# A change to a kernel

A Trainium2 kernel in raw Bass. Each change is traced through the code before it is run; then its result is given, and at the end why.

## The inputs

From the reference program:

~~~python
D_MODEL = 2048
BATCH = 1
SEQ = 256
DEPTH = 1
D_HGRN = D_MODEL // 2
HGRN_HEAD_DIM = 128
HGRN_HEADS = D_HGRN // HGRN_HEAD_DIM
D_CONV = D_MODEL - D_HGRN
D_MIX = D_HGRN + D_CONV
CONV_WIDTH = 3
CHUNK = 64
D_FF = -(-8 * D_MODEL // (3 * 256)) * 256
EPS = 1e-6
SPLIT_SIZES = (D_HGRN, D_HGRN, D_HGRN, D_HGRN, D_HGRN, D_CONV, D_CONV, D_CONV)
D_IN_PROJ = sum(SPLIT_SIZES)
SPLIT_OFFSETS = [int(o) for o in np.cumsum(SPLIT_SIZES)[:-1]]
N_HEADS_MLA = 8
Q_LORA_RANK = 512
KV_LORA_RANK = 512
QK_NOPE_DIM = 128
QK_ROPE_DIM = 64
QK_HEAD_DIM = QK_NOPE_DIM + QK_ROPE_DIM
V_HEAD_DIM = 128
MLA_WIDTH = N_HEADS_MLA * V_HEAD_DIM
N_HEADS_SB = 8
SB_HEAD_DIM = 128
SB_WIDTH = N_HEADS_SB * SB_HEAD_DIM
D_FF_2 = -(-8 * D_MODEL // (3 * 256)) * 256
D_IN = Q_LORA_RANK + KV_LORA_RANK + QK_ROPE_DIM + 3 * SB_WIDTH + 2 * D_MODEL
Q_BLOCK = 128
ROPE_THETA = 10000.0
_drawn_inputs = setup_inputs
def setup_inputs(seed=0):
    out = dict(first_inputs(seed))
    for name, value in second_inputs(seed + 1).items():
        if name != "x":
            out[name + "_2"] = value
    return out
def setup_inputs(seed=0):
    import zlib
    import numpy as np
    out = dict(_drawn_inputs(seed))
    spreads = {}
    factors = {'hgrn_norm_w': 6.934,
     'ffn_norm_w': 4.356,
     'final_norm_w': 2.677,
     'g_norm1_2': 7.138,
     'g_norm2_2': 4.209,
     'g_q_latent_2': 8.0,
     'g_kv_latent_2': 8.0,
     'g_q_head_2': 8.0,
     'g_k_head_2': 8.0}
    for name, (base, spread) in spreads.items():
        noise = np.random.default_rng([zlib.crc32(name.encode()), seed]).standard_normal(out[name].shape)
        drawn = base * np.exp(spread * noise) if base else spread * noise
        out[name] = __import__('jax').numpy.asarray(drawn.astype(out[name].dtype))
    for name, factor in factors.items():
        out[name] = (out[name] * factor).astype(out[name].dtype)
    return out
~~~

## The kernel

This version passes the check below. Parts that the changes do not touch are left out, as marked.

~~~python
from contextlib import ExitStack
import numpy as np
import concourse.bass as bass
from concourse import mybir
F32 = mybir.dt.float32
F32R = mybir.dt.float32r
U8 = mybir.dt.uint8
ALU = mybir.AluOpType
ACT = mybir.ActivationFunctionType
AX_X = mybir.AxisListType.X
ds = bass.ds
P = 128
S = 256
TT = S // P
D = 2048
KT = D // P
NB = 512
CK = 2
# ... lines 19 to 21 left out
DH = 1024
HEADS = DH // P
FF = 5632
FKT = FF // P
GH_HEADS = 2
GROUPS = HEADS // GH_HEADS
GW = GH_HEADS * P
LEVELS = 7
NOPE, ROPE, VD = 128, 64, 128
QH = NOPE + ROPE
LAT = 512
C_PE, C_SB, C_GA = 2 * LAT, 2 * LAT + ROPE, 2 * LAT + ROPE + 3 * DH
# ... lines 34 to 58 stand in the diff
        (r > t).astype(np.float32),
        np.ones((P, P), np.float32),
        before, np.ones((P, P), np.float32), before,
        (r % 32 == t % 32).astype(np.float32),
    ], 1)
    causal = np.where(t <= r, 0.0, -1e30)
# ... lines 65 to 71 stand in the diff
class Count:
    def __init__(self, eng, sem):
        self.eng, self.sem, self.n, self.shift = eng, sem, 0, 0
    def done(self, ins):
        ins.then_inc(self.sem, 1)
        self.n += 1
        self.eng.wait_ge(self.sem, self.n + self.shift)
# ... lines 79 to 83 left out
def build_program(nc, a, out):
    V, A, T = nc.vector, nc.scalar, nc.tensor
    with ExitStack() as ctx:
        def sb(name, shape, dt=F32, stack=ctx):
            return stack.enter_context(nc.sbuf_tensor(name, shape, dt))
        def sem(name):
            return ctx.enter_context(nc.semaphore(name))
        ada = sb("ada", [P, ADA * 4])
        raw = sb("raw", [P, RING, CK, NB])
        hi = sb("hi", [P, RING, CK, NB], F32R)
        lo = sb("lo", [P, RING, CK, NB], F32R)
# ... lines 95 to 109 stand in the diff
            m_gk = sb("m_gk", [P, ROPE], stack=use)
        ada_acc = sb("ada_acc", [P, NB])
        bada = sb("bada", [P, ADA * 4])
        cact = sb("cact", [P, KT])
        small = sb("small", [P, 6, 32])
        mod = sb("mod", [P, KT])
        ident = plain[:, 0:P]
        after = plain[:, P:2 * P]
# ... lines 118 to 148 left out
        with ExitStack() as use:
            xn = sb("xn", [P, TT, D], stack=use)
            stage = sb("stage", [P, 2, CK, S], stack=use)
            with ExitStack() as inner:
                wrow = sb("wrow", [P, D], stack=inner)
            with ExitStack() as inner:
                ada_ring3 = sb("ada_ring3", [P, ADA_RING, CK, NB], stack=inner)
# ... lines 156 to 170 stand in the diff
            h_c = sb("h_c", [P, 4 * P], stack=use)
            h_o = sb("h_o", [P, 4 * P], stack=use)
            h_sq = sb("h_sq", [P, 4 * P], stack=use)
        with ExitStack() as use:
# ... lines 175 to 183 left out
        with ExitStack() as use:
# ... lines 185 to 213 left out
            y_b = sb("y_b", [P, HEADS, S], stack=use)
        with ExitStack() as use:
            acc = use.enter_context(nc.psum_tensor("acc", [P, 2, TT, NB], F32))
            tp = use.enter_context(nc.psum_tensor("tp", [P, 2, NB], F32))
# ... lines 218 to 224 stand in the diff
        s_piece = [sem(f"x_piece{j}") for j in range(4)]
        s_ident, s_gain = sem("ident_loaded"), sem("gain_loaded")
        raw_ready = [sem(f"raw_ready{k}") for k in range(RING)]
        hi_ready, lo_ready = sem("hi_ready"), sem("lo_ready")
        chunk_used = sem("chunk_used")
        acc_free = [sem("acc_free0"), sem("acc_free1")]
        ada_ready = [sem(f"ada_ready{k}") for k in range(ADA_RING)]
        ada_used, ada_summed, ada_col, ada_kept = sem("ada_used"), sem("ada_summed"), sem("ada_col"), sem("ada_kept")
# ... lines 233 to 245 left out
        CH, BL = {}, {}
# ... lines 247 to 258 left out
        def sp_chunk(sp, c, i, per, src, n=NB):
            if c >= RING or later(i):
                sp.wait_ge(lo_ready, i * per + c - RING + 1)
# ... lines 262 to 273 left out
        def pe_chunk(pe, c, i, per, into, kt, first, last, n=NB, left=(op_hi, op_lo), half=None):
# ... lines 275 to 294 left out
        def sp_pairs(sp, name, n, src, also=None):
# ... lines 296 to 415 left out
        def dve_operand(dve, cd, g0, n, kt0, only=None):
# ... lines 417 to 510 left out
        def dve_ada_at(dve, cd, n, ring, before=True):
# ... lines 512 to 517 left out
        def pe_ada_at(pe, n, before=True):
# ... lines 519 to 521 left out
        s_tr, s_cols, s_cact = sem("setup_transposed"), sem("setup_columns"), sem("setup_c")
        s_table = sem("tables_loaded")
# ... lines 524 to 560 left out
                row += 1
            pool.dma_start(rows[0:96, 1], a["b_ada_2"][0].rearrange("(m p) -> m p", p=P)).then_inc(s_const, 16)
# ... lines 563 to 569 stand in the diff
            T.transpose(aux[:, 0, 0:16], rows[0:16, 0], ident[0:16, 0:16]).then_inc(s_tr, 1)
        def pe_columns(pe):
            pe.wait_ge(s_const, 11 * 16)
            T.transpose(aux[:, 1, 0:C_END], rows[0:C_END, 0], ident[0:C_END, 0:C_END])
            T.transpose(aux[:, 0, P:P + 96], rows[0:96, 1], ident[0:96, 0:96]).then_inc(s_tr, 1)
        def act_start(act):
            act.dma_start(ident, a["k_plain"][:, 0:P]).then_inc(s_ident, 16)
# ... lines 577 to 579 left out
        def act_columns(act):
            act.wait_ge(s_tr, 2)
            A.activation(cact[:], aux[:, 1, C_C:C_C + KT], ACT.Silu).then_inc(s_cact, 1)
        def dve_start(dve):
            V.memset(small[:, 4, 0:1], 0.0).then_inc(s_zero, 1)
            dve.wait_ge(s_tr, 1)
            V.tensor_copy(cols[:, 0:16], aux[:, 0, 0:16]).then_inc(s_cols, 1)
        def dve_columns(dve):
# ... lines 588 to 599 stand in the diff
            return ins
        def act_in1_readout(act, b):
# ... lines 602 to 604 left out
            act_scaled(act, IN1[b][0], acc[:, b % 2], IN1[b][1]).then_inc(acc_free[b % 2], 1)
        def act_in1(act):
            for c in range(32):
                if c == 0:
                    act_chunk(act, CH["in1"], 0, 32)
                    act.wait_ge(s_cols, 1)
# ... lines 611 to 632 left out
        def dve_in1(dve, cd):
            for c in range(32):
# ... lines 635 to 645 left out
                if c == 12:
                    norm_end(dve, cd, 0)
# ... lines 648 to 655 stand in the diff
                    dve_ada(dve, cd, A_IN1, 0, ADA_AT[c - 16], ada_ring0)
                if c == 27:
# ... lines 658 to 664 stand in the diff
                    pe.wait_ge(s_first, 16)
                elif g % 2 == 0 or g == 1:
# ... lines 667 to 670 left out
            for b in range(4):
                if b >= 2:
                    pe.wait_ge(acc_free[b % 2], 1)
                for k in range(8):
                    if b == 0:
                        if 0 < k < 7:
                            operand(k + 1)
                        pe.wait_ge(op_ready, OG["h1"] + k + 1)
# ... lines 679 to 692 stand in the diff
        def sp_rec(sp):
            for g in range(GROUPS):
# ... lines 695 to 699 left out
        def act_rec_gates(act, g):
# ... lines 701 to 709 stand in the diff
            act.wait_ge(h_sem["abs"], g + 1)
            A.activation(h_g[:], h_g[:], ACT.Exp, scale=-1.0).then_inc(h_sem["exp"], 1)
            act.wait_ge(h_sem["exp"], g + 1)
            A.activation(h_g[:], h_g[:], ACT.Ln, bias=1.0).then_inc(h_sem["ln"], 1)
        def act_rec_keys(act, g):
            act.wait_ge(h_sem["k"], g * 2 + 1)
            A.activation(h_k[:], h_k[:], ACT.Exp, scale=-1.0).then_inc(h_sem["k"], 1)
        def act_rec_readout(act, n):
# ... lines 718 to 738 stand in the diff
                    act_chunk(act, rec_chunk(g, k), 0, 4 * RC)
                    if k == 1:
                        if g:
                            act_rec_readout(act, 3 * g - 1)
                        else:
# ... lines 744 to 751 stand in the diff
                        if k == 16:
# ... lines 753 to 761 left out
        def dve_rec_keys(dve, cd, g):
            if g == 0:
                dve.wait_ge(acc_free[0], 2)
            if g == 2:
                dve.wait_ge(h_sem["blk"], 4)
            cd.done(V.tensor_copy(h_q[:], PR(0, g)))
            dve.wait_ge(h_sem["ln"], g + 1)
            for t in range(TT):
                ins = V.scalar_tensor_tensor(out=h_k[:, t], in0=zz(g)[:, t], scalar=0.0, in1=h_g[:, t], op0=ALU.max, op1=ALU.add)
                if t == 0:
                    cd.done(ins)
# ... lines 773 to 797 stand in the diff
                cd.done(V.copy_predicated(h_a[:].rearrange("p (x n) -> p x n", x=4), mk, aux[:, s % 2].rearrange("p (x n) -> p x n", x=4)))
# ... lines 799 to 821 stand in the diff
            sq = h_sq[:].rearrange("p (x n) -> p x n", x=4)
            cd.done(V.tensor_tensor(sq, o_heads, o_heads, ALU.mult))
            cd.done(V.tensor_reduce(ss, sq, AX_X, ALU.add))
            cd.done(V.tensor_scalar(v, ss, 1.0 / P, EPS, ALU.mult, ALU.add))
            V.reciprocal(r, v).then_inc(h_sem["var"], 1)
        def dve_rec_y(dve, cd, g):
            v, y, tmp = (small[:, j, 0:4] for j in (1, 3, 4))
            dve.wait_ge(h_sem["root"], g + 1)
            cd.done(V.tensor_tensor(tmp, y, y, ALU.mult))
            cd.done(V.tensor_tensor(tmp, tmp, v, ALU.mult))
            cd.done(V.tensor_scalar(tmp, tmp, -0.5, 1.5, ALU.mult, ALU.add))
            cd.done(V.tensor_tensor(y, y, tmp, ALU.mult))
            cd.done(V.tensor_tensor(o_heads, o_heads, y.unsqueeze(2).to_broadcast([P, 4, P]), ALU.mult))
# ... lines 835 to 842 stand in the diff
                    dve_chunk(dve, rec_chunk(g, k), 0, 4 * RC)
# ... lines 844 to 848 left out
                    if k == 3:
# ... lines 850 to 865 stand in the diff
                        if k == 17:
# ... lines 867 to 926 stand in the diff
                    ins = T.matmul(aux[:, s % 2, x4 * P:(x4 + 1) * P], kd[:, x4 * P:(x4 + 1) * P],
# ... lines 928 to 934 stand in the diff
                    pe.wait_ge(h_sem["blk"], 5)
                if g == GROUPS - 1:
# ... lines 937 to 946 left out
            for g in range(GROUPS):
                last = g == GROUPS - 1
                pe.wait_ge(h_sem["k"], g * 2 + 2)
                if g:
                    pe.wait_ge(h_sem["copied"], g)
                transposed(g, 0)
                transposed(g, 1)
                for k in range(RC):
                    if k == 0:
                        if g:
                            pe.wait_ge(h_sem["blk"], 3 * g - 1)
                        else:
                            pe.wait_ge(acc_free[0], 2)
# ... lines 960 to 982 stand in the diff
                            pe_conv(pe, 1)
# ... lines 984 to 987 left out
        cv = {n: sem("conv_" + n) for n in ("u", "tr", "evac", "y", "zero")}
# ... lines 989 to 991 left out
        def conv_bank(m):
            return (tp if m < CV_HALF else aux)[:, m % 2]
        def pe_conv(pe, m):
# ... lines 995 to 1001 stand in the diff
            for j, src in enumerate((cc, cb)):
                for t in range(TT):
                    ins = T.transpose(conv_bank(m)[:, (2 * j + t) * P:(2 * j + t + 1) * P], src[:, t, m * P:(m + 1) * P], ident)
            ins.then_inc(cv["tr"], 1)
        def act_conv(act, m):
            if m == 0:
                act.wait_ge(cv["zero"], 1)
            act.wait_ge(cv["tr"], m + 1)
# ... lines 1010 to 1014 left out
        def dve_conv_input(dve, half):
            dve.wait_ge(h_sem["blk"], 9 if half == 0 else 11)
            c = slice(half * NB, (half + 1) * NB)
            V.tensor_tensor(cc[:, :, c], cc[:, :, c], ch[:, :, c], ALU.mult).then_inc(cv["u"], 1)
        def dve_conv(dve, cd, m):
# ... lines 1020 to 1027 left out
            V.tensor_tensor(l, y, h.bitcast(F32), ALU.subtract).then_inc(cv["y"], 1)
        WK = (4, 5, 0, 1, 2, 3, 6, 7)
        LEFT = (((op2_hi, op2_lo), 0), ((op2_hi, op2_lo), 2)) + tuple(((op_hi, op_lo), kt) for kt in (0, 2, 4, 6, 12, 14))
        def sp_out1(sp):
            for c in range(32):
                b, k = c // 8, c % 8
# ... lines 1034 to 1040 stand in the diff
            for c in range(32):
                if c == 3:
                    act_rec_readout(act, 3 * GROUPS - 1)
# ... lines 1044 to 1080 left out
        def pe_out1(pe, ahead):
# ... lines 1082 to 1084 left out
            for c in range(32):
# ... lines 1086 to 1088 left out
                        pe.wait_ge(h_sem["blk"], 3 * GROUPS - 1 + b)
# ... lines 1090 to 1098 left out
                left, kt = LEFT[k]
                pe_chunk(pe, CH["out1"] + c, 0, 32, acc[:, b % 2], kt, k == 0, k == 7, left=left)
                if c == 0:
                    pe.wait_ge(h_sem["copied"], GROUPS)
# ... lines 1103 to 1202 left out
        def dve_product(dve, n, i, roots=None):
# ... lines 1204 to 1207 left out
            if later(i):
                dve.wait_ge(f["tr"], i)
# ... lines 1210 to 1217 left out
            dve.sem_inc(acc_free[p1])
        def dve_turn(dve, n, i):
            V.transpose(f_g[:].rearrange("p t n -> p (t n)"), f_a[:].rearrange("p t n -> p (t n)")).then_inc(ff[n]["tr"], 1)
        def dve_gu(dve, cd, n, feed, roots=None, begun=None):
# ... lines 1222 to 1224 left out
            def pair(i, with_ada):
                if with_ada and not isinstance(i, int):
                    cd.enter(i, 1, 9)
                for m in range(2):
                    for k in range(8):
# ... lines 1230 to 1237 left out
                        if roots and not later(i) and m == 1 and k == 3:
                            norm_end(dve, cd, roots)
                            for t in range(TT):
                                dve.sem_inc(norm_ready)
# ... lines 1242 to 1244 left out
                            dve_turn(dve, n, i - 1)
                        if with_ada:
# ... lines 1247 to 1252 stand in the diff
        def pe_gu(pe, n, feed):
            name = f"gu{n}"
            def at(with_ada):
                def f(i, k):
                    if with_ada:
# ... lines 1258 to 1263 stand in the diff
                pe_ada(pe, A_DN1 - 1, 0)
        STEPS = 44
        DN1_ADA = 5 * 8
# ... lines 1267 to 1276 stand in the diff
        def sp_dn(sp, n, w):
            for j in range(STEPS):
# ... lines 1279 to 1307 left out
        def dve_dn(dve, cd, n, lo_done, readout, roots=None):
            f, c0 = ff[n], CH[f"dn{n}"]
            for j in range(STEPS):
                q, kc = dn_at(j)
                dve.wait_ge(f["sp"], j + 1)
                V.tensor_tensor(f_lo[:, j % 2], hid[:, 2 * kc:2 * kc + 2, :], f_hi[:, j % 2].bitcast(F32), ALU.subtract).then_inc(lo_done, 1)
# ... lines 1314 to 1430 left out
        C2 = CH["in2"]
        G_UP, G_SB, G_GATE, G_PP, G_OUT, G_END = (CH[n] - C2 for n in ("up", "in2b", "in2c", "pp", "out2", "gu2"))
# ... lines 1433 to 1503 left out
        yb_split = sem("stick_out_split")
# ... lines 1505 to 1508 left out
        added, tail = sem("added"), sem("last_scaled")
# ... lines 1510 to 1552 left out
        def act_fetch(act, g):
# ... lines 1554 to 1560 left out
            two = slice(2 * g, 2 * g + 2)
# ... lines 1562 to 1768 left out
        def dve_second(dve, cd, out_readout):
            merged = lambda g: dve_operand(dve, cd, OG["merged"], 8, 0, only=[g])
            after = dve_second_steps(dve, "in2", xw2)
            for G in range(G_END):
# ... lines 1773 to 1796 left out
                if G == G_UP + 6:
# ... lines 1798 to 1802 left out
                    dve_rope_sums(cd, m_kr[:].unsqueeze(2), 1).then_inc(ml["kp"], 1)
# ... lines 1804 to 1807 left out
                if G in (G_UP + 9, G_UP + 10):
                    t = G - G_UP - 9
                    dve.wait_ge(ml["sq"], 1)
                    V.tensor_reduce(small[:, 0, 8 * t:8 * t + 8], q_sq[:, t].rearrange("p (h n) -> p h n", h=HEADS), AX_X, ALU.add).then_inc(ml["sum"], 1)
# ... lines 1812 to 1814 left out
                if G == G_UP + 13:
                    dve_rope_sums(cd, qv[:, :, :, NOPE:QH], HEADS).then_inc(ml["q"], 1)
# ... lines 1817 to 1820 left out
                if G == G_SB + 2:
# ... lines 1822 to 1828 left out
                    dve.sem_inc(ml["root"])
                for g in range(GROUPS):
                    if 3 <= G - mla_at(g) <= 10:
# ... lines 1832 to 1837 stand in the diff
                        done2(dve, 23)
                    for k in (2 * (G - G_PP - 2), 2 * (G - G_PP - 2) + 1):
                        dve_split_to(cd, op_hi[:, HEADS + CK * k:HEADS + CK * k + CK], op_lo[:, HEADS + CK * k:HEADS + CK * k + CK],
                                     y_b[:, CK * k:CK * k + CK], yb_split)
                n = ENDS.get(G - 3)
                if n is not None and 24 <= n < 32:
# ... lines 1844 to 1846 left out
                    dve.wait_ge(acc_free[bank2(23)], freed2(23))
                    V.tensor_tensor(mine, mine, acc[:, p], ALU.mult).then_inc(acc_free[p], 1)
                    if half:
                        dve.wait_ge(acc_free[p], freed2(n))
                        dve.wait_ge(acc_free[bank2(n - 1)], freed2(n - 1))
                        V.tensor_tensor(gate_cols(j), gate_cols(j), mine, ALU.add).then_inc(gated, 1)
# ... lines 1853 to 1863 left out
        def pe_latent(pe, j):
# ... lines 1865 to 1872 left out
            ins.then_inc(lt["tr"], 1)
        def pe_key_rope(pe):
            pe.wait_ge(acc_free[bank2(2)], freed2(2))
# ... lines 1876 to 1878 left out
            ins.then_inc(lt["tr"], 1)
# ... lines 1880 to 1974 left out
        def pe_second(pe, h2):
            n = 0
            for G in range(G_END):
# ... lines 1978 to 1987 left out
                elif G < G_SB:
                    k = (G - G_UP) % 2
                    kt = CK * k + (0 if G - G_UP < 6 else 4)
                    pe.wait_ge(lt["split"], kt // 2 + 1)
# ... lines 1992 to 1995 left out
                elif G < G_OUT:
                    k = (G - G_PP) % 4
                    if (G - G_PP) % 8 < 4:
                        pe.wait_ge(ml["op"], GROUPS)
                        pe_chunk(pe, c, 0, 4, into, CK * (k % 2), k == 0, k == 3, left=(ya_hi[k // 2], ya_lo[k // 2]))
                    else:
                        pe.wait_ge(yb_split, k + 1)
# ... lines 2003 to 2016 left out
                for g in range(GROUPS):
                    if 0 <= G - mla_at(g) <= 7:
# ... lines 2019 to 2024 stand in the diff
                if G in (G_OUT - 2, G_OUT - 1):
# ... lines 2026 to 2031 left out
        def _(sp):
# ... lines 2033 to 2041 left out
            for j in range(3):
                sp.wait_ge(added, 5 + j + 1)
                sp.dma_start(out[0][:, j * NB:(j + 1) * NB].rearrange("(t p) n -> p t n", p=P), x[:, :, j * NB:(j + 1) * NB]).then_inc(s_out, 16)
            for t in range(TT):
                sp.wait_ge(added, 9 + t)
# ... lines 2047 to 2071 left out
        def _(dve):
# ... lines 2073 to 2081 left out
            def readout2(name, q0):
                def f(i, m):
# ... lines 2084 to 2092 left out
                    if j == 3:
                        for t in range(TT):
# ... lines 2095 to 2100 left out
                            V.tensor_tensor(x[:, t, c], x[:, t, c], gt_tmp[:, t], ALU.add).then_inc(added, 1)
                        dve.sem_inc(acc_free[p])
                        dve.wait_ge(added, q0 + j + TT)
                        return
                    V.tensor_tensor(gt_tmp[:], acc[:, p], gt_row[:, c].unsqueeze(1).to_broadcast([P, TT, NB]), ALU.mult).then_inc(acc_free[p], 1)
                    dve.wait_ge(acc_free[p], (BL[name] + j) // 2 + 1)
                    V.tensor_tensor(x[:, :, c], x[:, :, c], gt_tmp[:], ALU.add).then_inc(added, 1)
                    dve.wait_ge(added, q0 + j + 1)
# ... lines 2109 to 2122 left out
        def _(pe):
# ... lines 2124 to 2128 left out
            def ffn1_feed(k):
                if k < 7:
                    b = BL["out1"] + (k + 1) // 2
                    pe.wait_ge(acc_free[b % 2], b // 2 + 1)
# ... lines 2133 to 2139 left out
        def _(pool):
            pool_row_loads(pool)
            pool.wait_ge(chunk_used, CH["dn1"] + 8)
            pool.dma_start(wrow[:], a["final_norm_w"].unsqueeze(0).to_broadcast([P, D])).then_inc(s_row, 16)
            pool.wait_ge(op_ready, OG["h2"] + 8)
            pool.dma_start(m_const[:], a["k_mla"]).then_inc(m_load, 16)
            pool.dma_start(m_pos[:], a["positions_2"][0].rearrange("(t p) -> p t", p=P), allow_slow_non_contiguous=True).then_inc(m_load, 16)
# ... lines 2147 to 2159 stand in the diff
    nc = bacc.Bacc("TRN2", target_bir_lowering=False, num_devices=1)
    arrays = {name: np.ascontiguousarray(v) for name, v in inputs.items()}
# ... lines 2162 to 2169 left out
~~~

## The check

Each version is built for the chip and then run in the instruction-level simulator with its race detector on. The run must end, and the outputs must be finite and agree with the reference within bounds. A version can fail by a data race, a semaphore race, a deadlock, NaN or inf, wrong values, a read of memory that it has not written, or a refusal by the build. The simulator fills memory that was never written with NaN and refuses most reads of bytes that still belong to an earlier tile. The race detector takes semaphore waits and drains, with what follows from them, as order. Queue order serves between TensorE's matmuls and transposes, except in the row-tile case below; on another engine it does not order a compute instruction's write after an earlier compute instruction's read, whatever the distance. It also counts as data races, when nothing orders them, two engines on one PSUM bank and 32-partition quadrant, reads included; two matmuls from different row tiles of one tiling mode into one bank and quadrant; and two Pool instructions in which different Q7 cores both read or both write the same 16 partitions, the cores being counted from each operand's start partition. A wait on an engine's compute instruction covers its earlier compute instructions. Most reads of SBUF or PSUM bytes last written under another tensor's name are refused, padding included.

## Change 1, to the kernel above

~~~diff
--- before.py
+++ after.py
@@ -34,25 +34,14 @@
 C_KV = HEADS * QH
 TRI = 3 * P
 ADA = 6 * D // NB
-def level_matrices():
+def level_masks():
     r = np.arange(P)[:, None]
     t = np.arange(P)[None, :]
-    fwd, bwd, masks = [], [], []
-    for l in range(LEVELS):
-        h = P >> (l + 1)
-        border = t // (2 * h) * (2 * h) + h
-        right = t >= border
-        fwd.append(np.where(right, (r >= border) & (r <= t), (r > t) & (r < border)))
-        bwd.append(np.where(right, (r >= border) & (r < t), (r >= t) & (r < border)))
-        masks.append((r // (2 * h) == t // (2 * h)) & (r // h != t // h))
-    masks.append(r == t)
-    fwd = fwd[:6] + [fwd[6], r > t, fwd[6], r <= t]
-    bwd = bwd[:6] + [bwd[6], r >= t, bwd[6], r < t]
-    return np.concatenate(fwd + bwd, 1).astype(np.float32), np.concatenate(masks, 1).astype(np.float32)
+    masks = [(r // (2 << s) == t // (2 << s)) & (r >> s != t >> s) for s in range(LEVELS)]
+    return np.concatenate(masks, 1).astype(np.float32)
 def shape_constants():
     r = np.arange(P)[:, None]
     t = np.arange(P)[None, :]
-    levels, masks = level_matrices()
     before = (r < t).astype(np.float32)
     plain = np.concatenate([
         (r == t).astype(np.float32),
@@ -65,7 +54,7 @@
     half = ROPE // 2
     freqs = np.float32(10000.0) ** (-np.arange(half, dtype=np.float32) / np.float32(half))
     mla = np.concatenate([causal, np.zeros((P, P)), causal, np.tile(freqs, (P, 1))], 1).astype(np.float32)
-    return {"k_levels": levels, "k_masks": masks, "k_plain": plain, "k_mla": mla}
+    return {"k_masks": level_masks(), "k_plain": plain, "k_mla": mla}
 C_ATTN, C_FFN, C_GN1, C_GN2, C_C, C_CONV, C_GQL, C_GKV, C_HN, C_GQH, C_GKH, C_END = 0, 16, 32, 48, 64, 80, 104, 108, 112, 120, 121, 122
 def later(i):
     return not isinstance(i, int) or i > 0
@@ -95,15 +84,15 @@
         op_hi = sb("op_hi", [P, KT, S], F32R)
         op_lo = sb("op_lo", [P, KT, S], F32R)
         with ExitStack() as use:
-            h_e = sb("h_e", [P, 2, 2, 4 * P], stack=use)
+            h_w = sb("h_w", [P, 4 * 4 * P], stack=use)
             h_kd = sb("h_kd", [P, 2, 4 * P], stack=use)
             h_qd = sb("h_qd", [P, 2, 4 * P], stack=use)
         x = sb("xres", [P, TT, D])
         plain = sb("plain", [P, 7 * P])
         with ExitStack() as use:
             ya_hi = [sb(f"ya_hi{j}", [P, HEADS // 2, S], F32R, stack=use) for j in range(2)]
-        levels = sb("levels", [P, 20 * P], F32R)
-        masks = sb("masks", [P, 8 * P], U8)
+        masks = sb("masks", [P, LEVELS * P], U8)
+        masks_end = sb("masks_end", [P, P], U8)
         cols = sb("cols", [P, C_END])
         with ExitStack() as use:
             m_gq = sb("m_gq", [P, ROPE], stack=use)
@@ -156,15 +145,11 @@
             gt_row = sb("gt_row", [P, D], stack=use)
         with ExitStack() as use:
             rows = sb("rows", [P, 2, P], stack=use)
-            levels_in = sb("levels_in", [P, 20 * P], stack=use)
-            masks_in = sb("masks_in", [P, 8 * P], stack=use)
+            masks_in = sb("masks_in", [P, LEVELS * P], stack=use)
         with ExitStack() as use:
-            with ExitStack() as inner:
-                h_g = sb("h_g", [P, TT, 2, GW], stack=inner)
-            g_hi = sb("g_hi", [P, TT, 2, GW], F32R, stack=use)
+            h_g = sb("h_g", [P, TT, 2, GW], stack=use)
             h_k = sb("h_k", [P, TT, 2, GW], stack=use)
             h_q = sb("h_q", [P, TT, GW], stack=use)
-            g_lo = sb("g_lo", [P, TT, 2, GW], F32R, stack=use)
             h_qT = sb("h_qT", [P, 4 * P], stack=use)
             h_kT = sb("h_kT", [P, 2, 4 * P], stack=use)
             h_a = sb("h_a", [P, 4 * P], stack=use)
@@ -218,7 +203,6 @@
             aux = use.enter_context(nc.psum_tensor("aux", [P, 2, NB], F32))
         with ExitStack() as use:
             below = use.enter_context(nc.psum_tensor("below", [P, TT, NB], F32))
-            ex = use.enter_context(nc.psum_tensor("ex", [P, 4, NB], F32))
         banks = ctx.enter_context(nc.psum_tensor("banks", [P, 8, NB], F32))
         s_const = sem("const_loaded")
         s_first, s_zero = sem("x_first_columns"), sem("zero_written")
@@ -563,7 +547,6 @@
         def act_table_loads(act):
             act.dma_start(plain[:, P:], a["k_plain"][:, P:]).then_inc(s_table, 16)
             act.dma_start(masks_in[:], a["k_masks"]).then_inc(s_table, 16)
-            act.dma_start(levels_in[:], a["k_levels"]).then_inc(s_table, 16)
         def pe_start(pe):
             pe.wait_ge(s_ident, 16)
             pe.wait_ge(s_gain, 16)
@@ -588,12 +571,9 @@
             dve.wait_ge(s_tr, 2)
             V.tensor_copy(cols[:, 16:C_END], aux[:, 1, 16:C_END]).then_inc(s_cols, 1)
             V.tensor_copy(bada[:], aux[:, 0, P:P + 96]).then_inc(s_cols, 1)
-        def dve_tables(dve, part):
-            dve.wait_ge(s_table, 3 * 16)
-            if part == 0:
-                V.tensor_copy(masks[:], masks_in[:]).then_inc(s_cols, 1)
-            else:
-                V.tensor_copy(levels[:], levels_in[:]).then_inc(s_cols, 1)
+        def dve_tables(dve):
+            dve.wait_ge(s_table, 2 * 16)
+            V.tensor_copy(masks[:], masks_in[:]).then_inc(s_cols, 1)
         def act_scaled(act, dst0, src, func):
             for t in range(TT):
                 ins = A.activation(proj[:, t, dst0:dst0 + NB], src[:, t], func, scale=r0[:, t:t + 1])
@@ -648,8 +628,8 @@
                     cd.done(V.tensor_copy(r0, small[:, 3, 0:TT]))
                     for t in range(TT):
                         dve.sem_inc(norm_ready)
-                if c in (11, 13):
-                    dve_tables(dve, (c - 11) // 2)
+                if c == 11:
+                    dve_tables(dve)
                 if c >= 16 and c - 16 in ADA_AT:
                     if ADA_AT[c - 16] == 0:
                         dve.wait_ge(s_cact, 1)
@@ -658,7 +638,6 @@
                     dve_rec_keys(dve, cd, 0)
                 if c == 29:
                     dve_rec_gates(dve, cd, 0)
-                    dve_rec_split(dve, 0)
         def pe_in1(pe):
             def operand(g):
                 if g == 0:
@@ -679,14 +658,19 @@
                     pe_chunk(pe, CH["in1"] + 8 * b + k, 0, 32, acc[:, b % 2], CK * k, k == 0, k == 7)
                     if b == 0 and k == 3:
                         pe_columns(pe)
-        h_sem = {n: sem("rec_" + n) for n in ("abs", "exp", "ln", "k", "split", "tr", "trq", "x", "e", "d", "s", "a", "o", "var", "root", "blk", "copied", "alone", "y")}
+        h_sem = {n: sem("rec_" + n) for n in ("abs", "exp", "ln", "k", "gates", "tr", "trq", "x", "e", "d", "s", "a", "o", "var", "root", "blk", "copied", "alone", "y")}
         def PR(c0, g):
             return proj[:, :, ds(g * GW + c0, GW)]
         def zz(g):
             return proj[:, :, DH:3 * DH].rearrange("p t (d n) -> p t d n", d=2)[:, :, :, ds(g * GW, GW)]
-        NX = LEVELS + 3
         ST = LEVELS + 1
-        XS = ST // 2
+        W_AS, W_AP, W_BS, W_BP = (j * 4 * P for j in range(4))
+        def strided(ap, first, *dims):
+            return bass.AP(ap.tensor, ap.offset + first, [list(ap.ap[0])] + [list(d) for d in dims])
+        def two_halves(ap, first, apart, h):
+            return strided(ap, first, (apart, 2), (2 * h, 4 * P // (2 * h)), (1, h))
+        def two_edges(ap, first, apart, h):
+            return strided(ap, first, (apart, 2), (2 * h, 4 * P // (2 * h)), (0, h))
         RC = 24
         def rec_chunk(g, k):
             return CH["in1b"] + RC * g + k
@@ -701,9 +685,9 @@
             if g == 0:
                 for p in range(2):
                     act.wait_ge(acc_free[p], 1)
-                act.wait_ge(s_cols, 5)
+                act.wait_ge(s_cols, 4)
             else:
-                act.wait_ge(h_sem["x"], XS * g)
+                act.wait_ge(h_sem["gates"], g)
             if g == 2:
                 act.wait_ge(h_sem["blk"], 3)
             A.activation(h_g[:], zz(g), ACT.Abs).then_inc(h_sem["abs"], 1)
@@ -718,21 +702,18 @@
             c0, func = REC[n // 3][n % 3]
             act.wait_ge(chunk_used, CH["in1b"] + 8 * (n + 1))
             act_scaled(act, c0, acc[:, 1 if n % 3 == 2 else 0], func).then_inc(h_sem["blk"], 1)
-        def act_rec_e(act, g, s):
-            act.wait_ge(h_sem["x"], XS * g + s // 2 + 1)
-            if s >= 2:
-                act.wait_ge(h_sem["d"], 4 * (ST * g + s - 1))
-            elif g:
-                act.wait_ge(h_sem["d"], 4 * ST * g)
+        def act_rec_factors(act, g):
+            if g:
+                act.wait_ge(h_sem["d"], 3 * ST * g)
             else:
                 act.wait_ge(tp_ready, OG["h1"] + 8)
-            A.activation(h_e[:, s % 2].rearrange("p d (t h n) -> p (d t) h n", t=TT, h=GH_HEADS),
-                         ex.rearrange("p b (h l n) -> p b h l n", h=GH_HEADS, l=2)[:, :, :, s % 2, :], ACT.Exp).then_inc(h_sem["e"], 1)
+            for d, first in ((0, W_AP), (1, W_BS)):
+                act.wait_ge(h_sem["x"], 2 * g + d + 1)
+                A.activation(h_w[:, first:first + 4 * P], tp[:, d], ACT.Exp).then_inc(h_sem["e"], 1)
         def act_rec_root(act, g):
             act.wait_ge(h_sem["var"], g + 1)
             A.activation(small[:, 3, 0:4], small[:, 2, 0:4], ACT.Sqrt).then_inc(h_sem["root"], 1)
         def act_rec(act):
-            E_AT = {6: (0, 1), 8: (2, 3), 10: (4,), 11: (5,), 14: (6,), 15: (7,)}
             for g in range(GROUPS):
                 last = g == GROUPS - 1
                 for k in range(RC):
@@ -744,8 +725,8 @@
                             act_in1_readout(act, 3)
                     if k == 2 and g:
                         act_rec_root(act, g - 1)
-                    for s in E_AT.get(k, ()):
-                        act_rec_e(act, g, s)
+                    if k == 6:
+                        act_rec_factors(act, g)
                     if k in (9, 17):
                         act_rec_readout(act, 3 * g + (k - 9) // 8)
                     if not last:
@@ -773,25 +754,21 @@
             ins.then_inc(h_sem["k"], 1)
         def dve_rec_gates(dve, cd, g):
             for t in range(TT):
-                cd.done(V.scalar_tensor_tensor(out=zz(g)[:, t], in0=zz(g)[:, t], scalar=0.0, in1=h_g[:, t], op0=ALU.min, op1=ALU.subtract))
-            for t in range(TT):
-                cd.done(V.tensor_scalar(g_hi[:, t], zz(g)[:, t], 1.0, None, ALU.mult))
-        def dve_rec_split(dve, g):
-            for t in range(TT):
-                ins = V.tensor_tensor(g_lo[:, t], zz(g)[:, t], g_hi[:, t].bitcast(F32), ALU.subtract)
-            ins.then_inc(h_sem["split"], 1)
+                ins = V.scalar_tensor_tensor(out=zz(g)[:, t], in0=zz(g)[:, t], scalar=0.0, in1=h_g[:, t], op0=ALU.min, op1=ALU.subtract)
+            ins.then_inc(h_sem["gates"], 1)
         def dve_trq(dve, g, j):
             dst = (h_qT[:], h_kT[:, 0], h_kT[:, 1])[j]
             dve.wait_ge(h_sem["tr"], g * 3 + j + 1)
             V.tensor_copy(dst, tp[:, j % 2]).then_inc(h_sem["trq"], 1)
-        def dve_eye(dve, cd, g):
-            dve.wait_ge(h_sem["s"], g * (ST + 1) + 1)
-            dve.sem_inc(h_sem["alone"])
-            eye = masks[:, LEVELS * P:(LEVELS + 1) * P].unsqueeze(1).to_broadcast([P, 4, P])
-            cd.done(V.copy_predicated(h_a[:].rearrange("p (x n) -> p x n", x=4), eye, aux[:, 1].rearrange("p (x n) -> p x n", x=4)))
-            dve.sem_inc(h_sem["a"])
+        diag = small[:, 5, 16:20]
+        def dve_diagonal(dve, cd, g):
+            dve.wait_ge(h_sem["k"], g * 2 + 2)
+            tk = h_sq[:].rearrange("p (t n) -> p t n", t=TT)
+            cd.done(V.tensor_tensor(tk, h_k[:, :, 0], h_k[:, :, 1], ALU.add))
+            cd.done(V.tensor_tensor(tk, tk, h_q[:], ALU.mult))
+            cd.done(V.tensor_reduce(diag, h_sq[:].rearrange("p (x n) -> p x n", x=4), AX_X, ALU.add))
         def dve_keep(dve, cd, g, s):
-            dve.wait_ge(h_sem["s"], g * (ST + 1) + s + 2)
+            dve.wait_ge(h_sem["s"], g * ST + s + 1)
             if s < LEVELS:
                 dve.sem_inc(h_sem["alone"])
                 mk = masks[:, s * P:(s + 1) * P].unsqueeze(1).to_broadcast([P, 4, P])
@@ -799,23 +776,34 @@
                 dve.sem_inc(h_sem["a"])
             else:
                 V.tensor_copy(h_c[:], aux[:, s % 2]).then_inc(h_sem["a"], 1)
-        def dve_decay(dve, g, s):
-            dve.wait_ge(h_sem["e"], ST * g + s + 1)
-            dve.wait_ge(h_sem["s"], g * (ST + 1) + max(s, 1))
-            kd, qd, e = h_kd[:, s % 2], h_qd[:, s % 2], h_e[:, s % 2]
-            if s < LEVELS:
-                h = P >> (s + 1)
-                left, right = ((lambda ap, j=j, h=h: ap.rearrange("p (b two h) -> p b two h", two=2, h=h)[:, :, j, :]) for j in range(2))
-            else:
-                left, right = (lambda ap: ap[:, 0:GW]), (lambda ap: ap[:, GW:2 * GW])
-            V.tensor_tensor(left(kd), left(h_kT[:, 0]), left(e[:, 0]), ALU.mult).then_inc(h_sem["d"], 1)
-            V.tensor_tensor(right(kd), right(h_kT[:, 1]), right(e[:, 1]), ALU.mult).then_inc(h_sem["d"], 1)
-            V.tensor_tensor(right(qd), right(h_qT[:]), right(e[:, 0]), ALU.mult).then_inc(h_sem["d"], 1)
-            V.tensor_tensor(left(qd), left(h_qT[:]), left(e[:, 1]), ALU.mult).then_inc(h_sem["d"], 1)
+        def dve_decay(dve, cd, g, s):
+            if s == 0:
+                dve.wait_ge(h_sem["e"], 2 * g + 2)
+            if g or s >= 2:
+                dve.wait_ge(h_sem["s"], g * ST + max(s - 1, 0))
+            kd, qd = h_kd[:, s % 2], h_qd[:, s % 2]
+            h = 1 << s if s < LEVELS else GW
+            V.tensor_tensor(two_halves(kd, 0, h, h), two_halves(h_kT[:], 0, 4 * P + h, h), two_halves(h_w[:], W_AS, W_BP - W_AS + h, h),
+                            ALU.mult).then_inc(h_sem["d"], 1)
+            left, right = ((lambda ap, j=j: ap.rearrange("p (b two h) -> p b two h", two=2, h=h)[:, :, j, :]) for j in range(2))
+            V.tensor_tensor(right(qd), right(h_qT[:]), right(h_w[:, W_AP:W_AP + 4 * P]), ALU.mult).then_inc(h_sem["d"], 1)
+            V.tensor_tensor(left(qd), left(h_qT[:]), left(h_w[:, W_BS:W_BS + 4 * P]), ALU.mult).then_inc(h_sem["d"], 1)
+        def dve_widen(dve, cd, s):
+            h = 1 << s
+            outer = two_halves(h_w[:], W_AS, W_BP - W_AS + h, h)
+            cd.done(V.tensor_tensor(outer, outer, two_edges(h_w[:], W_AP + 2 * h - 1, W_BS - W_AP - 2 * h + 1, h), ALU.mult))
+            inner = two_halves(h_w[:], W_AP + h, W_BS - W_AP - h, h)
+            cd.done(V.tensor_tensor(inner, inner, two_edges(h_w[:], W_AP + h - 1, W_BS - W_AP + 1, h), ALU.mult))
         o_heads = h_o[:].rearrange("p (x n) -> p x n", x=4)
         def dve_copied(dve, g):
             dve.wait_ge(h_sem["o"], g + 1)
-            V.tensor_copy(h_o[:], tp[:, 0]).then_inc(h_sem["copied"], 1)
+            v = PR(3 * DH, g)
+            for x4 in range(4):
+                t, h = x4 // 2, x4 % 2
+                c = slice(x4 * P, (x4 + 1) * P)
+                ins = V.scalar_tensor_tensor(out=h_o[:, c], in0=v[:, t, h * P:(h + 1) * P], scalar=diag[:, x4:x4 + 1],
+                                             in1=tp[:, 0, c], op0=ALU.mult, op1=ALU.add)
+            ins.then_inc(h_sem["copied"], 1)
         def dve_rec_norm(dve, cd, g):
             dve.wait_ge(h_sem["copied"], g + 1)
             ss, v, r = (small[:, j, 0:4] for j in (0, 1, 2))
@@ -835,8 +823,9 @@
             dve.wait_ge(h_sem["blk"], 1 if g < 2 else 6)
             V.tensor_tensor(PR(4 * DH, g), PR(4 * DH, g), h_o[:].rearrange("p (t n) -> p t n", t=TT), ALU.mult).then_inc(h_sem["y"], 1)
         def dve_rec(dve, cd):
-            D_AT = {6: (0, 1), 8: (2,), 10: (3,), 12: (4,), 14: (5,), 16: (6,), 18: (7,)}
-            dve.wait_ge(s_cols, 5)
+            cd.done(V.memset(h_a[:], 0.0))
+            D_AT = {6: 0, 7: 1, 9: 2, 11: 3, 13: 4, 15: 5, 16: 6, 18: 7}
+            dve.wait_ge(s_cols, 4)
             for g in range(GROUPS):
                 last = g == GROUPS - 1
                 for k in range(RC):
@@ -850,16 +839,17 @@
                         if g < 3:
                             dve_ada_keep(dve, A_IN1 + g, 0)
                         dve_trq(dve, g, 2)
-                        dve.wait_ge(h_sem["trq"], g * 4 + 3)
-                        V.tensor_tensor(h_kd[:, 1], h_kT[:, 0], h_kT[:, 1], ALU.add).then_inc(h_sem["trq"], 1)
                     if k == 4 and g:
                         dve_rec_y(dve, cd, g - 1)
                     if k == 5:
-                        dve_eye(dve, cd, g)
+                        dve_diagonal(dve, cd, g)
+                        cd.done(V.memset(strided(h_w[:], W_AS, (W_BP - W_AS, 2), (1, 4 * P)), 1.0))
                     if k >= 8 and k % 2 == 0:
                         dve_keep(dve, cd, g, k // 2 - 4)
-                    for s in D_AT.get(k, ()):
-                        dve_decay(dve, g, s)
+                    if k in D_AT:
+                        dve_decay(dve, cd, g, D_AT[k])
+                        if D_AT[k] < LEVELS:
+                            dve_widen(dve, cd, D_AT[k])
                     if g < 2 and k in ADA_REC:
                         dve_ada(dve, cd, A_REC + g, 0, ADA_REC[k], ada_ring0)
                     if not last:
@@ -867,60 +857,42 @@
                             dve_rec_keys(dve, cd, g + 1)
                         if k == 19:
                             dve_rec_gates(dve, cd, g + 1)
-                        if k == 21:
-                            dve_rec_split(dve, g + 1)
                         if k == 23:
                             dve_copied(dve, g)
                     else:
                         if k == 7:
                             dve_conv_input(dve, 0)
                         if k == 15:
-                            dve.wait_ge(h_sem["x"], XS * GROUPS)
+                            dve.wait_ge(h_sem["tr"], 3 * GROUPS)
                             V.memset(cv_u[:], 0.0).then_inc(cv["zero"], 1)
                         if 19 <= k < 23:
                             dve_conv(dve, cd, k - 19)
                         if k == 23:
                             dve_conv_input(dve, 1)
         def pe_rec(pe):
-            pe.wait_ge(s_cols, 5)
+            pe.wait_ge(s_cols, 4)
             def transposed(g, j):
                 if j == 2:
-                    pe.wait_ge(h_sem["trq"], g * 4 + 1)
+                    pe.wait_ge(h_sem["trq"], g * 3 + 1)
                 for x4 in range(4):
                     t, h = x4 // 2, x4 % 2
                     src = (h_q[:, t], h_k[:, t, 0], h_k[:, t, 1])[j]
                     ins = T.transpose(tp[:, j % 2, x4 * P:(x4 + 1) * P], src[:, h * P:(h + 1) * P], ident)
                 ins.then_inc(h_sem["tr"], 1)
-            def exponents(g, j):
-                if j == 0:
-                    pe.wait_ge(h_sem["split"], g + 1)
-                    pe.wait_ge(h_sem["trq"], g * 4 + 3)
-                    if g:
-                        pe.wait_ge(h_sem["blk"], 3 * g)
-                    else:
-                        pe.wait_ge(acc_free[1], 2)
-                if g or j:
-                    pe.wait_ge(h_sem["e"], ST * g + 2 * j)
+            def gates_turned(g):
+                pe.wait_ge(h_sem["gates"], g + 1)
+                pe.wait_ge(h_sem["trq"], g * 3 + 3)
                 for d in range(2):
-                    for t in range(TT):
-                        lev = d * NX + (2 * j if j < 3 else LEVELS - 1 + 2 * t)
-                        for h in range(GH_HEADS):
-                            for part, gg in enumerate((g_hi, g_lo)):
-                                ins = T.matmul(ex[:, 2 * d + t, h * GW:(h + 1) * GW], gg[:, t, d, h * P:(h + 1) * P],
-                                               levels[:, lev * P:(lev + 2) * P], start=part == 0, stop=part == 1)
-                ins.then_inc(h_sem["x"], 1)
-            def eye(g):
-                pe.wait_ge(h_sem["trq"], g * 4 + 4)
-                if g:
-                    pe.wait_ge(h_sem["a"], g * (ST + 1))
-                pe.wait_ge(ada_kept, min(g + 1, 3))
-                for x4 in range(4):
-                    ins = T.matmul(aux[:, 1, x4 * P:(x4 + 1) * P], h_kd[:, 1, x4 * P:(x4 + 1) * P],
-                                   h_qT[:, x4 * P:(x4 + 1) * P], start=True, stop=True)
-                ins.then_inc(h_sem["s"], 1)
+                    for x4 in range(4):
+                        t, h = x4 // 2, x4 % 2
+                        ins = T.transpose(tp[:, d, x4 * P:(x4 + 1) * P], zz(g)[:, t, d, h * P:(h + 1) * P], ident)
+                    ins.then_inc(h_sem["x"], 1)
             def scores(g, s):
-                pe.wait_ge(h_sem["d"], 4 * (ST * g + s + 1))
-                pe.wait_ge(h_sem["a"], g * (ST + 1) + max(s, 1))
+                pe.wait_ge(h_sem["d"], 3 * (ST * g + s + 1))
+                if g or s >= 2:
+                    pe.wait_ge(h_sem["a"], g * ST + max(s - 1, 0))
+                if s == 1:
+                    pe.wait_ge(ada_kept, min(g + 1, 3))
                 kd, qd = h_kd[:, s % 2], h_qd[:, s % 2]
                 for x4 in range(4):
                     y4 = x4 if s < LEVELS else (x4 + 2) % 4
@@ -928,7 +900,7 @@
                                    qd[:, y4 * P:(y4 + 1) * P], start=True, stop=True)
                 ins.then_inc(h_sem["s"], 1)
             def output(g):
-                pe.wait_ge(h_sem["a"], (g + 1) * (ST + 1))
+                pe.wait_ge(h_sem["a"], (g + 1) * ST)
                 if g < 2:
                     pe.wait_ge(acc_free[1], 2)
                 else:
@@ -960,23 +932,21 @@
                     if k == 8:
                         pe.wait_ge(h_sem["blk"], 3 * g + 1)
                     if k == 16:
-                        pe.wait_ge(h_sem["e"], ST * (g + 1))
+                        if g:
+                            pe.wait_ge(h_sem["blk"], 3 * g)
+                        else:
+                            pe.wait_ge(acc_free[1], 2)
                     pe_chunk(pe, rec_chunk(g, k), 0, 4 * RC, acc[:, k // 16], CK * (k % 8), k % 8 == 0, k % 8 == 7)
                     if k == 1:
                         if g < 3:
                             if g:
-                                pe.wait_ge(h_sem["a"], g * (ST + 1))
+                                pe.wait_ge(h_sem["a"], g * ST)
                             pe_ada(pe, A_IN1 + g, 0)
                         transposed(g, 2)
                     if k == 3:
-                        exponents(g, 0)
-                        eye(g)
-                    if k == 5:
-                        exponents(g, 1)
+                        gates_turned(g)
                     if 5 <= k <= 19 and k % 2:
                         scores(g, (k - 5) // 2)
-                    if k in (7, 11):
-                        exponents(g, 2 if k == 7 else 3)
                     if last:
                         if k == 16:
                             pe_conv(pe, 0)
@@ -995,7 +965,7 @@
             if m in (0, CV_HALF):
                 pe.wait_ge(cv["u"], 1 + m // CV_HALF)
             if m == CV_HALF:
-                pe.wait_ge(h_sem["a"], GROUPS * (ST + 1))
+                pe.wait_ge(h_sem["a"], GROUPS * ST)
                 pe.wait_ge(h_sem["blk"], 3 * GROUPS)
             elif m >= 2:
                 pe.wait_ge(cv["y"], m - 1)
@@ -1034,7 +1004,7 @@
                 sp_chunk(sp, CH["out1"] + c, 0, 32, w_out[WK[k]][:, :, b * NB:(b + 1) * NB])
                 if c in (5, 7, 10, 15):
                     if c == 5:
-                        sp.wait_ge(h_sem["a"], GROUPS * (ST + 1))
+                        sp.wait_ge(h_sem["a"], GROUPS * ST)
                     x_piece(sp, (5, 7, 10, 15).index(c))
         def act_out1(act):
             scale = col(C_HN)
@@ -1247,6 +1217,9 @@
                             ada_at(i, 8 * m + k)
                         elif n == 2 and isinstance(i, int) and 8 * m + k == 2:
                             dve_ada_keep(dve, ADA - 1, 0)
+                        elif n == 2 and isinstance(i, int) and 8 * m + k == 6:
+                            dve.wait_ge(added, 5)
+                            dve_row(dve, 1)
                 if with_ada and not isinstance(i, int):
                     cd.leave(10 if n == 1 else 3)
             gu_turns(dve, n, pair)
@@ -1258,6 +1231,8 @@
                         pe_ada_at(pe, A_GU1 if n == 1 else A_GU2, before=False)(i, k)
                     elif n == 2 and isinstance(i, int) and k == 1:
                         pe_ada(pe, ADA - 1, 0)
+                    elif n == 2 and isinstance(i, int) and k == 5:
+                        pe_row(pe, 1, 80)
                 return f
             gu_turns(pe, n, lambda i, with_ada: pe_pair(pe, name, i, at(with_ada), feed=feed))
             if n == 1:
@@ -1267,10 +1242,17 @@
         def dn_at(j):
             return j // 22, j % 22
         row_out, row_in = sem("gate_row_stored"), sem("gate_row_spread")
+        row_turned, row_kept = sem("gate_row_transposed"), sem("gate_row_kept")
         gate_rows = nc.dram_tensor("gate_rows", (2, D), F32, kind="Internal").ap()
-        def pool_row_out(pool, n, base):
-            pool.wait_ge(ada_kept, base // 4 + 4)
-            pool.dma_start(gate_rows[n].rearrange("(k p) -> p k", p=P), ada[:, base:base + KT], allow_slow_non_contiguous=True).then_inc(row_out, 16)
+        def pe_row(pe, n, base):
+            pe.wait_ge(ada_kept, base // 4 + 4)
+            T.transpose(aux[0:KT, 0, 0:P], ada[:, base:base + KT], ident).then_inc(row_turned, 1)
+        def dve_row(dve, n):
+            dve.wait_ge(row_turned, n + 1)
+            V.tensor_copy(gt_row[0:KT, 0:P], aux[0:KT, 0, 0:P]).then_inc(row_kept, 1)
+        def pool_row_out(pool, n):
+            pool.wait_ge(row_kept, n + 1)
+            pool.dma_start(gate_rows[n].rearrange("(k p) -> k p", p=P), gt_row[0:KT, 0:P]).then_inc(row_out, 16)
         def pool_row_in(pool, n):
             pool.wait_ge(row_out, 16 * n + 16)
             pool.dma_start(gt_row[:], gate_rows[n].unsqueeze(0).to_broadcast([P, D])).then_inc(row_in, 16)
@@ -1832,6 +1814,9 @@
                         dve_mla(dve, cd, g, G - mla_at(g))
                     if 6 <= G - stick_at(g) <= 12:
                         dve_stick(dve, cd, g, G - stick_at(g))
+                if G == G_PP + 8:
+                    dve.wait_ge(yb_split, HEADS // CK)
+                    dve_row(dve, 0)
                 if G in (G_PP + 2, G_PP + 3):
                     if G == G_PP + 2:
                         dve.wait_ge(sk["op"], GROUPS)
@@ -2019,6 +2004,8 @@
                         pe_mla(pe, g, G - mla_at(g))
                     if 3 <= G - stick_at(g) <= 11:
                         pe_stick(pe, g, G - stick_at(g))
+                if G == G_PP + 7:
+                    pe_row(pe, 0, 32)
                 for j in (0, 1):
                     if G - (G_PP + 9 + 8 * j) in (0, 1):
                         pe_merged(pe, 2 * j + G - (G_PP + 9 + 8 * j))
@@ -2147,13 +2134,9 @@
             pool.wait_ge(ada_col, A_GU2)
             pool.dma_start(m_gq[:], a["g_q_head_2"][:, NOPE:QH].to_broadcast([P, ROPE])).then_inc(m_gain, 16)
             pool.dma_start(m_gk[:], a["g_k_head_2"][:, NOPE:QH].to_broadcast([P, ROPE])).then_inc(m_gain, 16)
-            pool_row_out(pool, 0, 32)
-            pool.wait_ge(yb_split, HEADS // CK)
-            pool.wait_ge(lo_ready, C2 + G_PP + 8)
-            pool_row_in(pool, 0)
-            pool_row_out(pool, 1, 80)
-            pool.wait_ge(added, 5)
-            pool_row_in(pool, 1)
+            for n in range(2):
+                pool_row_out(pool, n)
+                pool_row_in(pool, n)
 def kernel(**inputs):
     import concourse.bacc as bacc
     from concourse.bass_utils import run_bass_kernel_spmd
~~~

### Trace

1. Hunks in order:
   - Level matrices go; `level_masks` gives 7 masks, smallest level first.
   - `h_e` becomes `h_w` (2048 floats, same 8 KiB). `levels` goes, `masks` shrinks, `masks_end` is added.
   - `g_hi`, `g_lo` and `levels_in` go, so `h_qT` through `h_sq` move down 4 KiB. PSUM name `ex` goes.
   - `s_table` has 2 loads; `s_cols` totals 4. `split` becomes `gates`.
   - New address helpers. `act_rec_factors` writes two parts of `h_w` from `tp`.
   - `dve_diagonal`, `dve_decay`, `dve_widen`, and `dve_copied` with the diagonal term.
   - `gates_turned` replaces `exponents`. `eye` goes, and the counts of `s`, `a`, `d`, `trq` change. The `cv_u` wait changes.
   - Gate row: a PE transpose into `aux` bank 0, a DVE copy to `gt_row`, then DMA.

2. Masks. Level s accepts r, t in one block of 2<<s but in different halves. Each r≠t meets exactly one s in 0..6, and the diagonal meets none. `cd.done(V.memset(h_a[:], 0.0))` zeroes the diagonal once, and the predicated copies rewrite every other element in each group. This closes.

3. Setup counts. `s_table` gets plain and masks, 2·16. `s_cols` gets cols, cols, bada, masks = 4, and the waits ask for 4. `rows` takes bytes 0-1024 of its overlay and `masks_in` 1024-4608; `h_g` takes 0-4096 and `h_k` 4096-8192. ACT waits `s_cols` 4 before `h_g`, and DVE waits `ln` before `h_k`, so both overlays are ordered.

4. `h_a` now lies at 16-18 KiB, over `stage`. Could an operand read be outstanding? `dve_rec_keys` for g=0 waits `acc_free[0]` 2, the readout of block 2, which follows matmuls over all eight operand pairs. That closes it as far as the printed lines go. The conv buffers' sizes are left out.

5. Transposes. `trq` now gains 3 per group. `gates_turned(g)` waits `g * 3 + 3`, so both `tp` banks have been read. It increments `x` to 2g+1 and 2g+2; ACT waits the same values, reads bank d and increments `e`. While PE fills bank 1, ACT reads bank 0, so the banks differ. DVE waits `e` 2g+2. That chain also orders the `h_kT` and `h_qT` copies before their reads.

6. Arithmetic of the factors. Offsets: AS 0, AP 512, BS 1024, BP 1536. Starts: AS = BP = 1, AP and BS the gates.
   - s=0, h=1: kd left = k0·AS, kd right = k1·BP; qd right = q·AP, qd left = q·BS. These match the exclusive suffix and inclusive prefix forward, and the mirror backward.
   - Widening: AS left times AP at 2h−1, and BP right times BS at 0. Then AP right times AP at h−1, and BS left: 512+h−1 + 512+1 = 1024+h, the right half's total.
   - s=6, h=64: the second step of the outer edge is 512−128+1 = 385, landing at 1024. Blocks become 128.
   - s=7, h=256: one block, left is t=0 and right is t=1; `(x4 + 2) % 4` pairs them.
   The values are right and all factors are at most 1.

7. Operand shape. The new patterns have a partition dim and three free dims, such as `(apart, 2), (2 * h, ...), (1, h)`. The Trainium skill describes tensor_tensor as taking three 3-D patterns and gives operands four step/count pairs on the DMA-free side; whether the partition is counted among the three is not stated. `qv[:, :, :, NOPE:QH]` also reaches DVE with three free dims. A small risk remains. The zero step is on a read only.

8. Counts in the score pipeline. For g=1, s=3: decay waits `s` ≥ 8+2 = 10, so scores(1,1) has finished with the slot of parity 1. scores waits `d` ≥ 3·(8+4) = 36 and `a` ≥ 10, so keep(1,1) has read `aux` bank 1. keep(1,3) waits `s` ≥ 12. The last `a` is 32, the value that `sp_out1` waits for before x reuses these bytes. For s=1, `ada_kept` guards bank 1. No fault here.

9. `h_w` hazards between groups. ACT rewrites AP and BS after `d` ≥ 24g. The DVE memset of AS and BP at k=5 follows keep(g−1,7), which waited on scores, which waited on the decay reads. This closes.

10. `h_w` hazards inside a group. At k=6 of g=0, DVE issues
   `V.tensor_tensor(two_halves(kd, 0, h, h), ..., two_halves(h_w[:], W_AS, W_BP - W_AS + h, h), ALU.mult).then_inc(h_sem["d"], 1)`,
   then the two qd products, then at once `dve_widen(dve, cd, 0)`:
   `outer = two_halves(h_w[:], W_AS, W_BP - W_AS + h, h)` and `cd.done(V.tensor_tensor(outer, outer, ...))`.
   The kd product reads floats 0, 2, 4, ... of AS and 1, 3, 5, ... of BP. The outer product writes exactly those floats. Is there a wait between?
   `h_sem["d"]` is incremented, but only PE and ACT wait on it. The argument `cd` of `dve_decay` is unused in its body. `done` waits after its own instruction, so the wait of the outer product comes too late. The previous wait in DVE order (`e`, or `s`) precedes the kd product.
   DVE queue order does not order a write after an earlier read under this check. The pair is unordered on every schedule.

11. Could a later level be saved by chance? At k=7, s=1, after the widening of s=0, decay reads AS left and BP right with h=2, and the new outer product writes the same set, again with no wait between. The same holds at s=6. Each of seven levels in four groups has the pair.

12. The inner product writes AP right and BS left, which the qd products read. The wait on the outer product stands before it and covers earlier DVE instructions, so this half is ordered. The fault is limited to the first product of `dve_widen`.

13. Diagonal. `tk` is q·(k0+k1), summed per (t, head) into `small[:, 5, 16:20]`, each step through `cd.done`. `dve_copied` adds diag·v, with `tp` as its only PSUM tensor input. PE reads the same v before `o`. This closes.

14. `cv_u`: the wait `tr` ≥ 12 covers the PE reads of `h_k` and `h_q`. `h_g` reads are covered by `gates` through `e`. What else `cv_u` overlies is left out.

15. Gate rows. `aux[0:KT, 0, 0:P]` is [16, 128] from ada [128, 16], and `(k p) -> k p` stores the same order as before. `row_turned`, `row_kept`, `row_out` and `row_in` step in pairs. At G_PP+7 PE has waited `yb_split` 4. DVE copies in step G_PP+8, before the lo of chunk G_PP+9 that PE needs. Row 1 waits `ada_kept` 24 and `added` 5. No cycle appears in the printed lines.

16. Weighing: values, counts and space hold. One fault is likely: the kd product's read of AS and BP against the outer product's write in `dve_widen`, both on DVE, unordered. It is first met at g=0, k=6. The hidden overlays and the pattern-dim question are only possible faults. The forecast is a data race report on `h_w`.

Verdict before the run: it fails with a data race (chance of passing: 8 in 100).

### Result

The version read memory that it had not written, or went out of bounds.

~~~text
RuntimeError: Attempt to read data for sbuf tensor cols (id: 21) accessed memory that's potentially conflicting with
  - ya_hi0 (line 77, 
~~~

## Trying a fix

The cut message says that a read of `cols` meets bytes that may belong to `ya_hi0`; the rest of its list is missing. `ya_hi0` and `ya_hi1` take 2·4·256·4 = 8192 bytes in a stack that closes at once, so the next tensors start at the same base. Before, `levels` (10240) covered them and `cols` began at 11264. The change deletes `levels`; `masks` (896) and `masks_end` (128) put `cols` at 1024 to 1512. `ada_acc`, `bada`, `cact`, `small` and `mod` fall there too. The repair can reserve all 8192 bytes: allocating `ya_hi` in `ctx` frees every neighbour at once, where moving `cols` would not. Separately, step 10's unordered rewrite of `h_w` stands; a wait on `d` before `dve_widen` closes it.

~~~diff
--- before.py
+++ after.py
@@ -91,5 +91,5 @@
         plain = sb("plain", [P, 7 * P])
         with ExitStack() as use:
-            ya_hi = [sb(f"ya_hi{j}", [P, HEADS // 2, S], F32R, stack=use) for j in range(2)]
+            ya_hi = [sb(f"ya_hi{j}", [P, HEADS // 2, S], F32R) for j in range(2)]
         masks = sb("masks", [P, LEVELS * P], U8)
         masks_end = sb("masks_end", [P, P], U8)
@@ -850,4 +850,5 @@
                         dve_decay(dve, cd, g, D_AT[k])
                         if D_AT[k] < LEVELS:
+                            dve.wait_ge(h_sem["d"], 3 * (ST * g + D_AT[k] + 1))
                             dve_widen(dve, cd, D_AT[k])
                     if g < 2 and k in ADA_REC:
~~~

`ya_hi` now has bytes of its own, and `cols` starts 9216 bytes past the base, 2048 less than before the change, so space should hold. The added wait asks for exactly the three increments of each level so far, all issued earlier on DVE, so it cannot deadlock, and it puts the reads of `h_w` before `outer`. Left-out overlays beside the moved `h_qT` to `h_sq`, and the new gate-row use of `aux`, could still hide a race. Chance of passing: 66 in 100.

The patched version passed the check.

The pass confirms that giving `ya_hi` its own bytes cures the refusal; the patched version was not run on a chip. It gives up the overlay of 8192 bytes with `masks` and the names after it. The wait before `dve_widen` is not proven needed, nor is step 10's race proven. It waits for all three products, where the first increment would do for `outer`. No other printed place needs mending.

## Why change 1 failed

A closed `ExitStack` frees its bytes for the names that follow, and the check refuses most reads of bytes last written under another name. Before the change the tables in `levels`, which the second layer does not need, took the whole overlay, so no long-lived tensor lay there. A chip would be harmed too: nothing printed restores the overwritten gains, so a later read would return part of `ya_hi`. The `C_GN2` column is a likely one. The writes of `ya_hi` and the read of `cols` that the check refused are in left-out lines.

The trace in hindsight. Step 1 noted that `levels` goes, but no step asked what it covered. Steps 3 and 4 did such sums only for the overlays of `rows` and `masks_in` with `h_g` and `h_k`, and of `stage` with `h_a`, and step 16 said that space holds, which is false. The line of `ya_hi` with `stack=use` stood just above `masks` and the deleted `levels`.

Step 10 called a race certain on every schedule, step 11 extended it to seven levels in four groups, and step 16 made it the forecast. The failing run ended in another refusal, in the second layer, so the pair had executed in all four groups by then and the checker did not report it. By the rule as stated no printed wait of the failing version orders it.

Step 7's doubt over three free dims is answered for the build: the patched version keeps those operands. Its phrase "on the DMA-free side" means nothing.

To carry over. When a change deletes or shrinks a buffer that follows a closed `ExitStack`, add up the bytes again and list which long-lived tensors slide into the freed overlay. For each, see that neither it nor the overlaid buffer is written between a write of the other and the last read of that write.
